# A change to a kernel

A Trainium2 kernel in raw Bass. Each change is traced through the code before it is run; then its result is given, and at the end why.

## The inputs

From the reference program:

~~~python
D_MODEL = 1024
BATCH = 1
SEQ = 128
DEPTH = 2
DEC_BATCH = 1
DEC_SEQ = 256
PAST_LEN = 128
GRID_W = 64
N_EVEN = (DEPTH + 1) // 2
N_ODD = DEPTH // 2
D_A = D_MODEL // 2
D_B = D_MODEL // 2
B_GROUPS = 4
CHUNK = 128
D_EVEN_IN = 3 * D_A + 2 * D_B
D_C = D_MODEL // 4
C_GROUPS = 4
C_GW = D_C // C_GROUPS
N_HEADS = 12
QK_NOPE = 64
QK_ROPE = 32
V_DIM = 64
Q_LORA = 384
KV_LORA = 256
D_ODD_IN = D_C + Q_LORA + KV_LORA + QK_ROPE
ROPE_BASE = 10000.0
Q_BLOCK = 128
N_GROUPS_MOE = 4
EXPERTS_PER_GROUP = 4
N_EXPERTS = N_GROUPS_MOE * EXPERTS_PER_GROUP
TOP_K = 2
D_EXPERT = 256
EPS = 1e-6
MOD_SCALE = 0.5
kernel_name = "hybrid_diffusion_prefix_step"
~~~

The reference program's inputs, by name, type and shape:

~~~text
x_prompt: float32 [1, 128, 1024]
x_sample: float32 [1, 256, 1024]
cache_ckv: float32 [1, 1, 128, 256]
cache_kpe: float32 [1, 1, 128, 32]
c: float32 [1, 1024]
c_ctx: float32 [1024]
mod_w: float32 [2, 1024, 6144]
mod_b: float32 [2, 6144]
norm1_g: float32 [2, 1024]
norm2_g: float32 [2, 1024]
ev_w_in: float32 [1, 1024, 2560]
ev_conv_w: float32 [1, 3, 512]
ev_sgu_norm_g: float32 [1, 512]
ev_sgu_w: float32 [1, 4, 128, 128]
ev_sgu_b: float32 [1, 4, 128]
ev_w_out: float32 [1, 1024, 1024]
od_w_in: float32 [1, 1024, 928]
od_q_norm_g: float32 [1, 384]
od_w_uq: float32 [1, 384, 1152]
od_kv_norm_g: float32 [1, 256]
od_w_ukv: float32 [1, 256, 1536]
od_w_out: float32 [1, 1024, 1024]
moe_wg: float32 [2, 1024, 4]
moe_bg: float32 [2, 4]
moe_we: float32 [2, 1024, 4, 4]
moe_be: float32 [2, 4, 4]
moe_w1: float32 [2, 16, 1024, 256]
moe_w3: float32 [2, 16, 1024, 256]
moe_w2: float32 [2, 16, 256, 1024]
final_norm_g: float32 [1024]
~~~

## The kernel

This version passes the check below. Parts that the changes do not touch are left out, as marked.

~~~python
from contextlib import ExitStack
# ... lines 2 to 7 stand in the diff
P = 128
D = 1024
DC = D // P
TILES = 3
T = TILES * P
# ... lines 13 to 17 left out
Z_Q, Z_KV, Z_PE, Z_END = DCF, DCF + QL, DCF + QL + KVL, DCF + QL + KVL + ROPE
# ... lines 19 to 29 stand in the diff
            ev_w_in, ev_conv_w, ev_sgu_norm_g, ev_sgu_w, ev_sgu_b, ev_w_out, od_w_in, od_q_norm_g,
# ... lines 31 to 38 stand in the diff
                sems[name] = ctx.enter_context(nc.semaphore(name))
# ... lines 40 to 50 stand in the diff
        xn = sb("xn", [P, TILES, D])
        yT = sb("yT", [P, DC, T])
        mrow = [sb(f"mrow{l}", [P, 3, 512]) for l in range(2)]
        ga = sb("ga", [P, 2, D])
        cst = sb("cst", [P, C_END])
        condraw = sb("condraw", [P, 2, DC])
        cs32 = sb("cs32", [P, DC, 32])
        modcol = [sb(f"modcol{l}", [P, 3, DC, 2, 2]) for l in range(2)]
        scg = [sb(f"scg{l}", [P, 2, DC, 2]) for l in range(2)]
        gcol = sb("gcol", [P, 2, 2, DC])
        minus_half = sb("minus_half", [P, 1])
        ss = sb("ss", [P, 2 * TILES])
        rstd = sb("rstd", [P, 2 * TILES])
        convw = sb("convw", [P, 3, 4])
        sgug = sb("sgug", [P, 4])
        qg = sb("qg", [P, 3])
# ... lines 67 to 78 stand in the diff
        pr = scratch(1920, 384)
        cv = scratch(2304, 384)
        sguw = scratch(2688, 512).rearrange("p (g n) -> p g n", g=4)
# ... lines 82 to 98 left out
        pinv = scratch(9832, 3, OB)
        ktmp = scratch(9840, 64, OB).rearrange("p (k n) -> p k n", k=4)
        qnT = hT[:, 0:3, :]
# ... lines 102 to 111 stand in the diff
        def probs(t):
            return pr_s[:, (0, P, P + T)[t]:(P, P + T, P + 2 * T)[t]]
# ... lines 114 to 124 stand in the diff
            cursor[0] = s0 + n
# ... lines 126 to 132 stand in the diff
            loads.append((s0, src, shape, waits))
        def mod_items(l, i, limit=NSLOT):
# ... lines 135 to 138 left out
        def expert_places(l):
# ... lines 140 to 146 stand in the diff
            s0 = landed[name][0]
            return pool[:, s0 * SLOT:s0 * SLOT + a * b].rearrange("p (a b) -> p a b", a=a)
        mod_items(0, 0)
        for name, at, used in (("v", 2048, ("v_mm", 3)), ("gate_c", 512, ("conv_mm", 4)), ("xa", 1024, ("conv_mm", 4)),
                               ("gate_b", 0, ("conv_mm", 4)), ("u", 1536, ("sgu_mm", 4))):
# ... lines 152 to 157 left out
        places = [expert_places(0)]
# ... lines 159 to 172 left out
        def arrived(eng, name):
            s0, value = landed[name]
            eng.wait_ge(S(f"slot{s0}"), value)
        class Chain:
            def __init__(self, eng, name):
                self.eng, self.sem, self.n, self.turn, self.per = eng, S(name), 0, None, 0
            def link(self, ins):
                self.n += 1
                ins.then_inc(self.sem, 1)
                self.eng.wait_ge(self.sem, self.n if self.turn is None else self.turn * self.per + self.n)
# ... lines 183 to 187 left out
        def norm_columns(l, w):
            i, v = ((0, 0), (1, 1))[w]
# ... lines 190 to 205 stand in the diff
                s, w = 3 * u + k, (moe_w1, moe_w3, moe_w2)[k]
                sp.dma_start(pool[:, s * SLOT:(s + 1) * SLOT],
                             w[l, bass.ds(e, 1)].rearrange("a (p c) n -> p (a c n)", p=P)).then_inc(S(f"slot{s}"), 16)
            def experts(l):
# ... lines 210 to 229 stand in the diff
            for n in range(split, len(loads)):
# ... lines 231 to 233 left out
        def _(gps):
            for l in range(2):
                nc.gpsimd.memset(mrow[l][:, :, :], 0.0).then_inc(S("rows_zero"), 1)
            nc.gpsimd.memset(cs32[:, :, :], 0.0).then_inc(S("cs32_zero"), 1)
            ch = Chain(gps, "gps_chain")
            ch.link(nc.gpsimd.memset(minus_half[:, :], -0.5))
            def root(name, n, at, width):
                gps.wait_ge(S(name + "_ss"), n)
# ... lines 242 to 253 stand in the diff
                root("qc", t + 1, t, QL)
# ... lines 255 to 260 stand in the diff
        def _(act):
            a_ = nc.scalar
            ch = Chain(act, "act_chain")
            def row(src, n):
# ... lines 265 to 272 left out
            for dst, src in early:
                act.dma_start(dst, src).then_inc(S("early"), 16)
# ... lines 275 to 291 left out
            for dst, src in late:
                act.dma_start(dst, src).then_inc(S("late"), 16)
# ... lines 294 to 296 left out
            def squares(name, ready, dst, src, out):
                act.wait_ge(S(ready[0]), ready[1])
                a_.activation(dst, src, ACT.Square, accum_out=out).then_inc(S(name + "_ss"), 1)
# ... lines 300 to 311 left out
            def router_exps(l):
                act.wait_ge(*L(l, "gdiff", 1))
# ... lines 314 to 336 stand in the diff
                    a_.activation(ga[:, n // 2, (n % 2) * 512:(n % 2 + 1) * 512], ps[:, 6 + n % 2, :], ACT.Copy) \
# ... lines 338 to 340 left out
            a_.activation(cs32[:, :, 0:2], condraw[:, :, :].rearrange("p r c -> p c r"), ACT.Silu).then_inc(S("cs32"), 1)
            norm_squares("early", 16 * N_EARLY)
            norm_evacuate(0, 0)
            for t in range(TILES):
                squares("v", ("v_mm", t + 1), vn[:, t, :], ps[:, t, :], ss[:, 3 + t:4 + t])
            for j in range(4):
                act.wait_ge(S("conv_mm"), j + 1)
                if j:
                    act.wait_ge(S("gated"), j)
                a_.activation(gcs, ps[:, (3, 6)[j % 2], 0:T], ACT.Copy).then_inc(S("gate_c"), 1)
            act.wait_ge(S("sgu_tr"), 1)
            a_.activation(sguT, ps[:, 1, :].rearrange("p (g n) -> p g n", g=4), ACT.Copy).then_inc(S("sguT"), 1)
# ... lines 353 to 358 stand in the diff
            norm_squares("x2", 0)
            norm_evacuate(1, 0)
            for t in range(TILES):
                act.wait_ge(S("z_mm"), 2 * t + 2)
                ch.link(a_.activation(z[:, t, 512:Z_END], ps[:, 2 * t + 1, 0:Z_END - 512], ACT.Copy))
                act.sem_inc(S("z_high"), 1)
# ... lines 365 to 369 left out
            for cc in range(3):
                act.wait_ge(S("qn_tr"), cc + 1)
                a_.activation(qnT[:, cc, :], ps[:, cc, 0:T], ACT.Copy, scale=qg[:, cc:cc + 1]).then_inc(S("qnT"), 1)
# ... lines 373 to 377 left out
            for h in range(NH):
                act.wait_ge(S("k_mm"), h + 1)
                a_.activation(kT[0:NOPE, h % 2, :], ps[0:NOPE, 0, :], ACT.Copy).then_inc(S("kT"), 1)
                act.wait_ge(S("nmax"), h + 1)
                for t in range(TILES):
                    s_ap, p_ap = scores(t), probs(t)
                    ins = a_.activation(p_ap, s_ap, ACT.Exp, bias=nmax[:, t:t + 1], scale=SCALE,
                                        accum_out=psum_of[:, t:t + 1])
                ins.then_inc(S("probs"), 1)
# ... lines 387 to 392 stand in the diff
            gate_rows(1, 1)
            norm_squares("x2", TILES)
# ... lines 395 to 401 left out
        def _(dve):
            v_ = nc.vector
            ch = Chain(dve, "dve_chain")
            link = ch.link
            def mod_round(l, i):
# ... lines 407 to 409 left out
                v_.tensor_tensor(mrow[l][:, i, :], ps[:, 7, :], mrow[l][:, i, :], ALU.add).then_inc(S("mod_row"), 1)
                dve.wait_ge(*L(3 * l + i, "mod_cmm", 1))
                link(v_.tensor_copy(modcol[l][:, i].rearrange("p c v r -> p (c v r)"), ps[:, 6, 0:4 * DC]))
                dve.sem_inc(S("mod_col"), 1)
# ... lines 414 to 418 left out
            def normalise(k):
                for t in range(TILES):
                    dve.wait_ge(*L(k, "norm_root", t + 1))
                    v_.tensor_scalar(xn[:, t, :], x[:, t, :], rstd[:, t:t + 1], None, ALU.mult).then_inc(S("norm_xn"), 1)
# ... lines 423 to 431 left out
            def project_out(l):
                dve.wait_ge(*L(2 * l + 0, "gate_rows", 4))
                for t in range(TILES):
# ... lines 435 to 438 left out
                    v_.tensor_tensor(x[:, t, :], x[:, t, :], xn[:, t, :], ALU.add).then_inc(S("x1"), 1)
            def first_of(dst, values, top):
                b = (P, TILES, 4)
                link(v_.tensor_tensor(R["cand"], values, top.broadcast_to(b), ALU.is_equal))
                link(v_.tensor_tensor(R["cand"], R["cand"], first.broadcast_to(b), ALU.mult))
                link(v_.tensor_reduce(R["cmax"], R["cand"], AX, ALU.max))
                link(v_.tensor_tensor(dst, R["cand"], R["cmax"].broadcast_to(b), ALU.is_equal))
            def router(l):
                b, b44 = (P, TILES, 4), (P, TILES, 4, 4)
                dve.wait_ge(*L(l, "router_mm", 1))
                link(v_.tensor_tensor(R["logits"], ps[:, 6, 0:TILES * 20].rearrange("p (t n) -> p t n", t=TILES),
                                      rb[:, l, :].unsqueeze(1).broadcast_to((P, TILES, 20)), ALU.add))
                glog, elog = R["logits"][:, :, 0:NG], R["logits"][:, :, NG:].rearrange("p t (g e) -> p t g e", g=NG)
                link(v_.tensor_reduce(R["gmax"], glog, AX, ALU.max))
                v_.tensor_tensor(R["gdiff"], glog, R["gmax"].broadcast_to(b), ALU.subtract).then_inc(S("gdiff"), 1)
# ... lines 454 to 460 left out
                v_.tensor_tensor(R["ediff"], R["top2"], R["top1"], ALU.subtract).then_inc(S("ediff"), 1)
                first_of(R["hot2"], R["rest"], R["top2"])
                dve.wait_ge(*L(l, "gexp", 1))
                link(v_.tensor_reduce(R["gsum"], R["gexp"], AX, ALU.add))
                dve.wait_ge(*L(l, "eexp", 1))
# ... lines 466 to 501 stand in the diff
            norm_evacuate(0, 0)
            for t in range(TILES):
                dve.wait_ge(S("v_root"), t + 1)
                v_.tensor_scalar(vn[:, t, :], ps[:, t, :], rstd[:, 3 + t:4 + t], None, ALU.mult).then_inc(S("vn"), 1)
            dve.wait_ge(S("late"), 16 * (N_LATE + 4))
            for j in range(4):
# ... lines 508 to 512 left out
                dve.sem_inc(S("gated"), 1)
# ... lines 514 to 519 left out
                v_.tensor_tensor(yT[:, j, :], cv, ps[:, b2, 0:T], ALU.mult).then_inc(S("y_conv"), 1)
            for g in range(4):
# ... lines 522 to 527 left out
                dve.sem_inc(S("y_sgu"), 1)
            mod_round(0, 1)
            project_out(0)
# ... lines 531 to 537 stand in the diff
            normalise(2)
# ... lines 539 to 542 left out
            for t in range(TILES):
                dve.wait_ge(S("qc_root"), t + 1)
                v_.tensor_scalar(z[:, t, Z_Q:Z_KV], z[:, t, Z_Q:Z_KV], rstd[:, t:t + 1], None, ALU.mult).then_inc(S("qn"), 1)
# ... lines 546 to 548 left out
            def rotate(dst, src, t, tmp):
                shape = tuple(src.shape[:-2]) + (8,)
# ... lines 551 to 570 left out
            dve.sem_inc(S("kpe"), 1)
# ... lines 572 to 602 left out
            dve.sem_inc(S("q_rot"), 1)
            for kt in range(4):
                dve.wait_ge(S("v2_mm"), kt + 1)
                v_.tensor_copy(vv[:, kt, :], bank2((6, 3)[kt % 2], NH * VD)).then_inc(S("vv"), 1)
            def head_probs_out(h):
# ... lines 608 to 612 left out
                v_.tensor_copy(prT, bank2(4, 7 * P)).then_inc(S("pT"), 1)
            def head_out(h):
                dve.wait_ge(S("o_mm"), h + 1)
                v_.tensor_tensor(o[:, :, h * VD:(h + 1) * VD], ps[:, 6 + h % 2, 0:3 * VD].rearrange("p (t n) -> p t n", t=3),
                                 pinv.unsqueeze(2).broadcast_to((P, 3, VD)), ALU.mult).then_inc(S("o_out"), 1)
            dve.wait_ge(S("new_kv"), 32)
            for h in range(NH):
                dve.wait_ge(S("qT_tr"), h + 1)
                v_.tensor_copy(qT[0:QH, h % 2, :], ps[0:QH, 1, 0:T]).then_inc(S("qT"), 1)
# ... lines 622 to 627 left out
                v_.tensor_scalar(nmax, nmax, -SCALE, None, ALU.mult).then_inc(S("nmax"), 1)
# ... lines 629 to 637 left out
            project_out(1)
# ... lines 639 to 645 stand in the diff
            for t in range(TILES):
# ... lines 647 to 650 left out
        def _(pe):
            mm, tr = nc.tensor.matmul, nc.tensor.transpose
# ... lines 653 to 673 left out
            def wait_hT(l, w, n=TILES):
                pe.wait_ge(*L(2 * l + w, "norm_hT_act", n))
                pe.wait_ge(*L(2 * l + w, "norm_hT_dve", n))
            def gate_rows(l, k):
                i, v = ((1, 0), (2, 1))[k]
                for n in range(4):
                    r, half = n // 2, n % 2
                    if n >= 2:
                        pe.wait_ge(*L(2 * l + k, "gate_rows", n - 1))
                    at = 64 * v + 32 * half + r
                    mm(ps[:, 6 + n % 2, :], ident[:, at:at + 1].broadcast_to((P, P)), mrow[l][:, i, :], start=True, stop=True) \
                        .then_inc(S("gate_rows_mm"), 1)
            def project_out(l, parts):
                for t in range(TILES):
                    for n in range(2):
                        for k in range(DC):
                            ins = mm(ps[:, 2 * t + n, :], yT[:, k, t * P:(t + 1) * P],
                                     weight(parts[k // 4], 4, D)[:, k % 4, n * 512:n * 512 + 512], start=k == 0, stop=k == DC - 1)
                        ins.then_inc(S("out_mm"), 1)
            def router(l):
                pe.wait_ge(S("late"), 16 * (N_LATE + 4))
                wait_hT(l, 1)
                for t in range(TILES):
                    for at, w, n in ((0, wg, NG), (NG, we, NE)):
                        for cc in range(DC):
# ... lines 699 to 748 stand in the diff
            wait_hT(0, 0)
# ... lines 750 to 773 left out
            for g in range(4):
                bs, bu = (1, 4)[g % 2], (2, 3)[g % 2]
# ... lines 776 to 793 left out
            pe.wait_ge(*L(0, "gate_rows", 4))
# ... lines 795 to 801 stand in the diff
            mod_round(1, 0)
# ... lines 803 to 831 left out
            for cc in range(2):
                for kt in range(4):
                    src = ckv[:, cc::2] if kt == 1 else z[:, (0, None, 1, 2)[kt], Z_KV + cc:Z_PE:2]
# ... lines 835 to 924 left out
            pe.wait_ge(*L(2, "gate_rows", 4))
# ... lines 926 to 932 stand in the diff
    import numpy as np
    out = np.zeros((P, C_END), np.float64)
# ... lines 935 to 937 left out
    for at, n, tiles in ((C_CS1, P, 1), (C_CS2, 2 * P, 2)):
# ... lines 939 to 949 left out
    for t in range(2):
        tok = t * P + p
        for k, pos in enumerate((tok // GRID_W, tok % GRID_W)):
# ... lines 953 to 959 stand in the diff
       "od_w_uq", "od_kv_norm_g", "od_w_ukv", "od_w_out", "moe_wg", "moe_bg", "moe_we", "moe_be", "moe_w1",
# ... lines 961 to 974 left out
    for i, shape in enumerate(OUTS):
# ... lines 976 to 979 left out
~~~

## The check

Each version is built for the chip and then run in the instruction-level simulator with its race detector on. The run must end, and the outputs must be finite and agree with the reference within bounds. A version can fail by a data race, a semaphore race, a deadlock, NaN or inf, wrong values, a read of memory that it has not written, or a refusal by the build. The simulator fills memory that was never written with NaN and refuses most reads of bytes that still belong to an earlier tile. The race detector takes semaphore waits and drains, with what follows from them, as order. Queue order serves between TensorE's matmuls and transposes, except in the row-tile case below; on another engine it does not order a compute instruction's write after an earlier compute instruction's read, whatever the distance. It also counts as data races, when nothing orders them, two engines on one PSUM bank and 32-partition quadrant, reads included; two matmuls from different row tiles of one tiling mode into one bank and quadrant; and two Pool instructions in which different Q7 cores both read or both write the same 16 partitions, the cores being counted from each operand's start partition. A wait on an engine's compute instruction covers its earlier compute instructions. Most reads of SBUF or PSUM bytes last written under another tensor's name are refused, padding included.

## Change 1, to the kernel above

~~~diff
--- before.py
+++ after.py
@@ -2,6 +2,7 @@
 import concourse.bass as bass
 from concourse import mybir
 F32 = mybir.dt.float32
+I32 = mybir.dt.int32
 ALU = mybir.AluOpType
 ACT = mybir.ActivationFunctionType
 AX = mybir.AxisListType.X
@@ -19,11 +20,16 @@
 NE, NG, EPG, DE = 16, 4, 4, 256
 SLOT = 2048
 NSLOT = 12
-UNROLL = 4
-TURNS = NE // UNROLL
+HALF = P // 2
+PAIRS = NE // 2
+UNROLL = 2
+TURNS = PAIRS // UNROLL
+STEPS = PAIRS + (2 * T - PAIRS) // HALF + 1
+T_CUM, T_ALL, T_ROUNDS, T_END = 0, 8, 9, 17
 SCALE = float(QH) ** -0.5
 NEG = -3.0e38
-C_ID, C_CS1, C_CS2, C_CC, C_COS, C_SIN, C_FIRST, C_END = 0, 128, 384, 1408, 1664, 1696, 1728, 1732
+C_ID, C_CS1, C_CS2, C_CC, C_COS, C_SIN, C_FIRST = 0, 128, 384, 1408, 1664, 1696, 1728
+C_TRI, C_IOTA, C_TOK, C_HALF, C_ONE, C_END = 1732, 1860, 1988, 1991, 2007, 2008
 def cond_of(tile):
     return 0 if tile == 0 else 1
 def program(nc, x_prompt, x_sample, cache_ckv, cache_kpe, c, c_ctx, mod_w, mod_b, norm1_g, norm2_g,
@@ -31,8 +37,8 @@
             od_w_uq, od_kv_norm_g, od_w_ukv, od_w_out, moe_wg, moe_bg, moe_we, moe_be, moe_w1,
             moe_w3, moe_w2, final_norm_g, consts, y_prompt, y_sample, new_ckv, new_kpe):
     with ExitStack() as ctx:
-        def sb(name, shape):
-            return ctx.enter_context(nc.sbuf_tensor(name, shape, F32))
+        def sb(name, shape, dtype=F32):
+            return ctx.enter_context(nc.sbuf_tensor(name, shape, dtype))
         sems = {}
         def S(name):
             if name not in sems:
@@ -40,11 +46,12 @@
             return sems[name]
         TIMES = dict(mod_mm=1, mod_row=1, mod_cmm=1, mod_col=1, norm_root=3, norm_xn=3, norm_tr=3, norm_hT_act=3,
                      norm_hT_dve=3, norm_cols=1, gate_rows=4, gate_rows_mm=4, out_mm=6, x1=3, x2=3, router_mm=1,
-                     gdiff=1, gexp=1, ediff=1, eexp=1, up_mm=48, silu=48, hid=50, hid_tr=48, hidT=50, down_mm=48, acc=50)
+                     gdiff=1, gexp=1, ediff=1, eexp=1, h_tr=3, h_act=3, h_dve=3, mask=1, rank_mm=1, table=1, onehot=1,
+                     meta_mm=1, meta=1, pairs_done=1, y_rows=6 * 16)
         def L(k, name, n):
             return S(name), TIMES[name] * k + n
         RING = NSLOT * SLOT
-        pool = sb("pool", [P, RING + 8192])
+        pool = sb("pool", [P, RING + 8112])
         SCR = RING
         x = sb("x", [P, TILES, D])
         hT = sb("hT", [P, DC, T])
@@ -67,12 +74,16 @@
         wg = sb("wg", [P, 2, DC, NG])
         we = sb("we", [P, 2, DC, NE])
         rb = sb("rb", [P, 2, NG + NE])
-        gates = sb("gates", [P, TILES, NE])
-        rt = sb("rt", [P, 240])
+        idx = sb("idx", [P, STEPS], I32)
+        idx_now = sb("idx_now", [P, 1], I32)
+        slot_of = sb("slot_of", [P, 2 * TILES], I32)
+        table = sb("table", [P, T_END], I32)
+        h_rows = nc.dram_tensor("h_rows", (T, D), F32, kind="Internal").ap()
+        y_rows = nc.dram_tensor("y_rows", (STEPS * P, D), F32, kind="Internal").ap()
         ps = ctx.enter_context(nc.psum_tensor("ps", [P, 8, 512], F32))
         ident = cst[:, C_ID:C_ID + P]
         def scratch(at, n, base=SCR):
-            assert base + at + n <= RING + 8192
+            assert base + at + n <= RING + 8112
             return pool[:, base + at:base + at + n]
         vn = scratch(0, 1536).rearrange("p (t n) -> p t n", t=3)
         gcs = scratch(1536, 384)
@@ -102,10 +113,15 @@
         kvT = hT[:, 3:6, :].rearrange("p a b -> p (a b)")[:, 0:1024].rearrange("p (c n) -> p c n", c=2)
         fmid = [hT[:, :, :].rearrange("p a b -> p (a b)")[:, 2304:3072].rearrange("p (k n) -> p k n", k=2), qT]
         vv = xn[:, :, :].rearrange("p a b -> p (a b)").rearrange("p (t n) -> p t n", t=4)
-        acc = scratch(0, 3072).rearrange("p (t n) -> p t n", t=3)
-        sil = scratch(3072, 512).rearrange("p (b n) -> p b n", b=2)
-        hid = scratch(3584, 512).rearrange("p (b n) -> p b n", b=2)
-        hidT = scratch(4096, 512).rearrange("p (b c n) -> p b c n", b=2, c=2)
+        xg = scratch(0, D)
+        hTe = scratch(D, D)
+        ys = scratch(2 * D, D)
+        sil = scratch(3072, DE)
+        hid = scratch(3328, DE)
+        hidT = scratch(3584, DE).rearrange("p (c n) -> p c n", c=2)
+        rt = scratch(3840, 1800)
+        gate_in = scratch(5700, STEPS)
+        yg = [yT[:, :, :].rearrange("p a b -> p (a b)"), scratch(0, 3 * D)]
         finalg = scratch(6144, 1024)
         def scores(t):
             return (ps[:, 2, 0:P], ps[:, 2, P:512], ps[:, 3, 0:T])[t]
@@ -114,11 +130,18 @@
         R, at = {}, 0
         for name, n in (("logits", 20), ("gmax", 1), ("gdiff", 4), ("gexp", 4), ("cand", 4), ("cmax", 1), ("ghot", 4),
                         ("esel4", 16), ("esel", 4), ("top1", 1), ("hot1", 4), ("rest", 4), ("top2", 1), ("ediff", 1),
-                        ("hot2", 4), ("eexp", 1), ("gsum", 1), ("den", 1), ("w1", 1), ("w2", 1)):
+                        ("hot2", 4), ("eexp", 1), ("gsum", 1), ("den", 1), ("w1", 1), ("w2", 1), ("weights", 2),
+                        ("hot", 32), ("mask", 16), ("prod", 32), ("rank", 2), ("before", 2), ("half", 2), ("round", 2),
+                        ("step", 2), ("place", 2), ("row", 2), ("steps_hot", 2 * STEPS), ("steps_rhs", 4 * STEPS)):
             R[name] = rt[:, at:at + TILES * n].rearrange("p (t n) -> p t n", t=TILES)
             at += TILES * n
+        assert at + 6 * P <= 1800
+        place_hot = rt[:, at:at + 6 * P].rearrange("p (t k n) -> p t k n", t=TILES, k=2)
         R["esel4"] = R["esel4"].rearrange("p t (g e) -> p t g e", g=NG)
-        first = cst[:, C_FIRST:C_END].unsqueeze(1)
+        hot = R["hot"].rearrange("p t (k n) -> p t k n", k=2)
+        prod = R["prod"].rearrange("p t (k n) -> p t k n", k=2)
+        pairs = scratch(5740, 5 * PAIRS).rearrange("p (m q) -> p m q", m=5)
+        first = cst[:, C_FIRST:C_TRI].unsqueeze(1)
         landed, loads, owner, count, cursor = {}, [], {}, [0] * NSLOT, [0]
         def item(name, n, src, shape, used, limit=NSLOT):
             s0 = cursor[0] if cursor[0] + n <= limit else 0
@@ -126,7 +149,7 @@
             waits = {}
             for s in range(s0, s0 + n):
                 if s in owner:
-                    waits[owner[s][0]] = max(waits.get(owner[s][0], 0), owner[s][1])
+                    waits[owner[s][:-1]] = max(waits.get(owner[s][:-1], 0), owner[s][-1])
                 owner[s] = used
             count[s0] += 1
             landed[name] = (s0, 16 * count[s0])
@@ -140,7 +163,7 @@
             waits, before = [owner.get(s) for s in range(NSLOT)], list(count)
             for s in range(NSLOT):
                 count[s] += TURNS
-                owner[s] = ("down_mm", TILES * NE * (l + 1))
+                owner[s] = ("pair", l, T_CUM + PAIRS - 1 if s < NSLOT // 2 else T_ALL)
             cursor[0] = 0
             return waits, before
         def weight(name, a, b):
@@ -190,16 +213,26 @@
             return (lambda c, r: scg[l][:, w, c, r:r + 1]), (lambda c, r: modcol[l][:, i, c, v, r:r + 1])
         def bank2(b, n):
             return ps[:, b:b + 2, :].rearrange("p b n -> p (b n)")[:, 0:n]
+        def token_half(t, half):
+            return xn[:, t, half * 512:half * 512 + 512]
         N_EARLY, N_LATE = 9, 17
         HT_ACT = 4
-        STEPS = TILES * UNROLL
         block = ctx.enter_context(nc.Block())
         @block.sync
         def _(sp):
+            def steps_until(l, entry):
+                return sp.value_load(table[0:1, entry], min_val=1, max_val=STEPS)
+            def wait_used(key, v):
+                if key[0] == "pair":
+                    sp.wait_ge(*L(key[1], "table", 1))
+                    sp.wait_ge(S(f"L{key[1]}_down_mm"), steps_until(key[1], slice(v, v + 1)))
+                    sp.nop()
+                else:
+                    sp.wait_ge(S(key[0]), v)
             def load(n):
                 s0, src, (a, b), waits = loads[n]
                 for k, v in waits.items():
-                    sp.wait_ge(S(k), v)
+                    wait_used(k, v)
                 sp.dma_start(pool[:, s0 * SLOT:s0 * SLOT + a * b].rearrange("p (a b) -> p a b", a=a), src) \
                     .then_inc(S(f"slot{s0}"), 16)
             def expert_load(l, k, e, u):
@@ -210,20 +243,24 @@
                 waited = {}
                 for s in range(NSLOT):
                     if places[l][0][s]:
-                        k, v = places[l][0][s]
-                        if waited.get(k, 0) < v:
-                            sp.wait_ge(S(k), v)
-                            waited[k] = v
+                        *k, v = places[l][0][s]
+                        if waited.get(tuple(k), 0) < v:
+                            wait_used(k, v)
+                            waited[tuple(k)] = v
                     expert_load(l, s % 3, s // 3, s // 3)
+                sp.wait_ge(*L(l, "table", 1))
                 with sp.Fori(1, TURNS) as i:
                     for u in range(UNROLL):
-                        sp.wait_ge(*L(l, "up_mm", i * STEPS + (TILES * (u + 1) - STEPS)))
+                        steps = steps_until(l, bass.ds(i * UNROLL + (u + 1 - UNROLL), 1))
+                        sp.wait_ge(S(f"L{l}_up_mm"), steps)
                         sp.nop()
-                        expert_load(l, 0, i * UNROLL + u, u)
-                        expert_load(l, 1, i * UNROLL + u, u)
-                        sp.wait_ge(*L(l, "down_mm", i * STEPS + (TILES * (u + 1) - STEPS)))
+                        for e in range(2):
+                            expert_load(l, 0, i * 2 * UNROLL + (2 * u + e), 2 * u + e)
+                            expert_load(l, 1, i * 2 * UNROLL + (2 * u + e), 2 * u + e)
+                        sp.wait_ge(S(f"L{l}_down_mm"), steps)
                         sp.nop()
-                        expert_load(l, 2, i * UNROLL + u, u)
+                        for e in range(2):
+                            expert_load(l, 2, i * 2 * UNROLL + (2 * u + e), 2 * u + e)
             for n in range(split):
                 load(n)
             experts(0)
@@ -242,12 +279,37 @@
                 ch.link(nc.gpsimd.tensor_scalar(rstd[:, at:at + 1], ss[:, at:at + 1], 1.0 / width, EPS, ALU.mult, ALU.add))
                 nc.gpsimd.tensor_tensor(rstd[:, at:at + 1], rstd[:, at:at + 1], minus_half[:, :], ALU.pow) \
                     .then_inc(S(name + "_root"), 1)
+            def tokens_in_out(l):
+                def gather(index):
+                    nc.gpsimd.indirect_dma_start(out=xg, out_offset=None, in_=h_rows[:, :],
+                                                 in_offset=bass.IndirectOffsetOnAxis(ap=index, axis=0)) \
+                        .then_inc(S(f"L{l}_gathered"), 16)
+                gps.wait_ge(*L(l, "meta", 1))
+                gps.wait_ge(S(f"L{l}_stored"), 16)
+                gather(idx[:, 0:1])
+                n = gps.value_load(table[0:1, T_ALL:T_ALL + 1], min_val=PAIRS, max_val=STEPS - 1)
+                with gps.Fori(1, n + 1) as j:
+                    gps.wait_ge(S(f"L{l}_x_tr"), j)
+                    gps.nop()
+                    nc.gpsimd.tensor_copy(idx_now[:, :], idx[:, bass.ds(j, 1)]).then_inc(S(f"L{l}_idx_now"), 1)
+                    gps.wait_ge(S(f"L{l}_idx_now"), j)
+                    gps.nop()
+                    gather(idx_now[:, 0:1])
+                gps.wait_ge(S(f"L{l}_stored"), n * 16 + 16)
+                gps.nop()
+                for t in range(TILES):
+                    for k in range(2):
+                        nc.gpsimd.indirect_dma_start(out=yg[k][:, t * D:(t + 1) * D], out_offset=None, in_=y_rows[:, :],
+                                                     in_offset=bass.IndirectOffsetOnAxis(
+                                                         ap=slot_of[:, 2 * t + k:2 * t + k + 1], axis=0)) \
+                            .then_inc(S("y_rows"), 16)
             for t in range(TILES):
                 root("norm", t + 1, t, D)
             for t in range(TILES):
                 root("v", t + 1, 3 + t, 512)
             for t in range(TILES):
                 root("norm", TILES + t + 1, t, D)
+            tokens_in_out(0)
             for t in range(TILES):
                 root("norm", 2 * TILES + t + 1, t, D)
             for t in range(TILES):
@@ -255,6 +317,7 @@
                 root("kvc", t + 1, 3 + t, KVL)
             for t in range(TILES):
                 root("norm", 3 * TILES + t + 1, t, D)
+            tokens_in_out(1)
             for t in range(TILES):
                 root("norm", 4 * TILES + t + 1, t, D)
         @block.scalar
@@ -314,23 +377,30 @@
                 a_.activation(R["gexp"], R["gdiff"], ACT.Exp).then_inc(S("gexp"), 1)
                 act.wait_ge(*L(l, "ediff", 1))
                 a_.activation(R["eexp"], R["ediff"], ACT.Exp).then_inc(S("eexp"), 1)
+            def by_tokens(l):
+                for t in range(TILES):
+                    act.wait_ge(*L(l, "h_tr", t + 1))
+                    a_.activation(token_half(t, 0), ps[:, 2 * t, :], ACT.Copy) \
+                        .then_inc(S("h_act"), 1)
+                act.wait_ge(*L(l, "h_act", 3))
+                act.wait_ge(*L(l, "h_dve", 3))
+                act.dma_start(h_rows.rearrange("(t p) d -> p t d", p=P), xn[:, :, :]).then_inc(S(f"L{l}_stored"), 16)
             def experts(l):
-                def silu(n, b):
-                    act.wait_ge(*L(l, "up_mm", n + 1))
-                    a_.activation(sil[:, b, :], ps[:, b, 0:DE], ACT.Silu).then_inc(S("silu"), 1)
-                def hidT_copy(n, b):
-                    act.wait_ge(*L(l, "hid_tr", n + 1))
-                    a_.activation(hidT[:, b], ps[:, 2 + b, 0:DE].rearrange("p (c n) -> p c n", c=2), ACT.Copy) \
-                        .then_inc(S("hidT"), 1)
-                act.wait_ge(*L(l, "eexp", 1))
-                for _ in range(2):
-                    act.sem_inc(S("hidT"), 1)
-                with act.Fori(0, TURNS) as i:
-                    for s in range(STEPS):
-                        silu(i * STEPS + s, s % 2)
-                        if s:
-                            hidT_copy(i * STEPS + s - 1, (s - 1) % 2)
-                    hidT_copy(i * STEPS + STEPS - 1, (STEPS - 1) % 2)
+                def turned_tokens(j):
+                    act.wait_ge(S(f"L{l}_x_tr"), j + 1)
+                    a_.activation(hTe[:, 0:512], ps[:, 2, :], ACT.Copy).then_inc(S(f"L{l}_hTe_act"), 1)
+                turned_tokens(0)
+                n = act.value_load(table[0:1, T_ALL:T_ALL + 1], min_val=PAIRS, max_val=STEPS - 1)
+                with act.Fori(0, n) as j:
+                    act.wait_ge(S(f"L{l}_up_mm"), j + 1)
+                    a_.activation(sil, ps[:, 0, 0:DE], ACT.Silu).then_inc(S(f"L{l}_silu"), 1)
+                    turned_tokens(j + 1)
+                    act.wait_ge(S(f"L{l}_hid_tr"), j + 1)
+                    a_.activation(hidT, ps[:, 1, 0:DE].rearrange("p (c n) -> p c n", c=2), ACT.Copy) \
+                        .then_inc(S(f"L{l}_hidT"), 1)
+                    act.wait_ge(S(f"L{l}_ys"), j + 2)
+                    act.nop()
+                    act.dma_start(y_rows[bass.ds(j * P, P), :], ys).then_inc(S(f"L{l}_stored"), 16)
             def gate_rows(l, k):
                 for n in range(4):
                     act.wait_ge(*L(2 * l + k, "gate_rows_mm", n + 1))
@@ -353,6 +423,7 @@
             gate_rows(0, 0)
             norm_squares("x1", 0)
             norm_evacuate(0, 1)
+            by_tokens(0)
             router_exps(0)
             experts(0)
             gate_rows(0, 1)
@@ -387,6 +458,7 @@
             gate_rows(1, 0)
             norm_squares("x1", TILES)
             norm_evacuate(1, 1)
+            by_tokens(1)
             router_exps(1)
             experts(1)
             act.dma_start(finalg, row(final_norm_g, D)).then_inc(S("finalg"), 16)
@@ -466,36 +538,87 @@
                 link(v_.scalar_tensor_tensor(R["den"], R["eexp"], 1.0, R["gsum"], ALU.add, ALU.mult))
                 link(v_.reciprocal(R["w1"], R["den"]))
                 link(v_.tensor_tensor(R["w2"], R["w1"], R["eexp"], ALU.mult))
-                link(v_.tensor_tensor(R["hot1"], R["hot1"], R["w1"].broadcast_to(b), ALU.mult))
-                link(v_.tensor_tensor(R["hot2"], R["hot2"], R["w2"].broadcast_to(b), ALU.mult))
-                link(v_.tensor_tensor(R["hot1"], R["hot1"], R["hot2"], ALU.add))
-                link(v_.tensor_tensor(gates[:, :, :].rearrange("p t (g e) -> p t g e", g=NG),
-                                      R["ghot"].unsqueeze(3).broadcast_to(b44),
-                                      R["hot1"].unsqueeze(2).broadcast_to(b44), ALU.mult))
+                link(v_.tensor_copy(R["weights"][:, :, 0:1], R["w1"]))
+                link(v_.tensor_copy(R["weights"][:, :, 1:2], R["w2"]))
+            def place_tokens(l):
+                b44, b2n = (P, TILES, 4, 4), (P, TILES, 2, NE)
+                for k, name in enumerate(("hot1", "hot2")):
+                    link(v_.tensor_tensor(hot[:, :, k].rearrange("p t (g e) -> p t g e", g=NG),
+                                          R["ghot"].unsqueeze(3).broadcast_to(b44), R[name].unsqueeze(2).broadcast_to(b44), ALU.mult))
+                v_.tensor_tensor(R["mask"], hot[:, :, 0], hot[:, :, 1], ALU.add).then_inc(S("mask"), 1)
+                dve.wait_ge(*L(l, "rank_mm", 1))
+                most, rounds, s1, s2, s3 = (pairs[:, m, :] for m in range(5))
+                link(v_.tensor_reduce(most, ps[:, 7, 48:64].rearrange("p (q e) -> p q e", e=2), AX, ALU.max))
+                link(v_.tensor_scalar(rounds, most, float(HALF), 1.0, ALU.is_gt, ALU.add))
+                for m in range(2, T // HALF):
+                    link(v_.scalar_tensor_tensor(rounds, most, float(m * HALF), rounds, ALU.is_gt, ALU.add))
+                for src, dst, d in ((rounds, s1, 1), (s1, s2, 2), (s2, s3, 4)):
+                    v_.tensor_copy(dst[:, 0:d], src[:, 0:d])
+                    link(v_.tensor_tensor(dst[:, d:], src[:, d:], src[:, 0:PAIRS - d], ALU.add))
+                link(v_.tensor_tensor(s1, s3, rounds, ALU.subtract))
+                v_.tensor_copy(table[:, T_CUM:T_CUM + PAIRS], s1)
+                v_.tensor_copy(table[:, T_ROUNDS:T_END], rounds)
+                v_.tensor_copy(table[:, T_ALL:T_ALL + 1], s3[:, PAIRS - 1:PAIRS]).then_inc(S("table"), 1)
+                for name, of in (("rank", ps[:, 7, 0:48].rearrange("p (t n) -> p t n", t=TILES).unsqueeze(2).broadcast_to(b2n)),
+                                 ("half", cst[:, C_HALF:C_HALF + NE].unsqueeze(1).unsqueeze(1).broadcast_to(b2n))):
+                    link(v_.tensor_tensor(prod, hot, of, ALU.mult))
+                    link(v_.tensor_reduce(R[name], prod, AX, ALU.add))
+                for e in range(2):
+                    link(v_.tensor_tensor(prod.rearrange("p t k (q e) -> p t k q e", e=2)[:, :, :, :, e].rearrange("p t k q -> p (t k) q"),
+                                          hot.rearrange("p t k (q e) -> p t k q e", e=2)[:, :, :, :, e].rearrange("p t k q -> p (t k) q"),
+                                          s1.unsqueeze(1).broadcast_to((P, 2 * TILES, PAIRS)), ALU.mult))
+                link(v_.tensor_reduce(R["before"], prod, AX, ALU.add))
+                link(v_.tensor_scalar(R["round"], R["rank"], float(HALF), None, ALU.is_ge))
+                for m in range(2, T // HALF):
+                    link(v_.scalar_tensor_tensor(R["round"], R["rank"], float(m * HALF), R["round"], ALU.is_ge, ALU.add))
+                link(v_.tensor_tensor(R["step"], R["before"], R["round"], ALU.add))
+                link(v_.scalar_tensor_tensor(R["place"], R["round"], -float(HALF), R["rank"], ALU.mult, ALU.add))
+                link(v_.tensor_tensor(R["place"], R["place"], R["half"], ALU.add))
+                link(v_.scalar_tensor_tensor(R["row"], R["step"], float(P), R["place"], ALU.mult, ALU.add))
+                v_.tensor_copy(slot_of[:, :].rearrange("p (t k) -> p t k", k=2), R["row"])
+                link(v_.tensor_tensor(place_hot, cst[:, C_IOTA:C_IOTA + P].unsqueeze(1).unsqueeze(1).broadcast_to((P, TILES, 2, P)),
+                                      R["place"].unsqueeze(3).broadcast_to((P, TILES, 2, P)), ALU.is_equal))
+                bs = (P, TILES, 2, STEPS)
+                steps_hot = R["steps_hot"].rearrange("p t (k n) -> p t k n", k=2)
+                rhs = R["steps_rhs"].rearrange("p t (v k n) -> p t v k n", v=2, k=2)
+                link(v_.tensor_tensor(steps_hot, cst[:, C_IOTA:C_IOTA + STEPS].unsqueeze(1).unsqueeze(1).broadcast_to(bs),
+                                      R["step"].unsqueeze(3).broadcast_to(bs), ALU.is_equal))
+                link(v_.tensor_tensor(rhs[:, :, 0], steps_hot,
+                                      cst[:, C_TOK:C_TOK + TILES].unsqueeze(2).unsqueeze(3).broadcast_to(bs), ALU.mult))
+                v_.tensor_tensor(rhs[:, :, 1], steps_hot, R["weights"].unsqueeze(3).broadcast_to(bs), ALU.mult) \
+                    .then_inc(S("onehot"), 1)
+                dve.wait_ge(*L(l, "meta_mm", 1))
+                v_.tensor_copy(idx[:, :], ps[:, 6, 0:STEPS])
+                link(v_.tensor_copy(gate_in, ps[:, 6, STEPS:2 * STEPS]))
+                dve.sem_inc(S("meta"), 1)
+            def by_tokens(l):
+                for t in range(TILES):
+                    dve.wait_ge(*L(l, "h_tr", t + 1))
+                    v_.tensor_copy(token_half(t, 1), ps[:, 2 * t + 1, :]) \
+                        .then_inc(S("h_dve"), 1)
             def experts(l):
-                link(v_.memset(acc, 0.0))
-                for _ in range(2):
-                    dve.sem_inc(S("hid"), 1)
-                    dve.sem_inc(S("acc"), 1)
-                def gated_hidden(n, e, t, b):
-                    dve.wait_ge(*L(l, "silu", n + 1))
-                    v_.scalar_tensor_tensor(hid[:, b, :], ps[:, b, DE:2 * DE], gates[:, t, bass.ds(e, 1)], sil[:, b, :],
-                                            ALU.mult, ALU.mult).then_inc(S("hid"), 1)
-                def accumulate(n, t, b):
-                    dve.wait_ge(*L(l, "down_mm", n + 1))
-                    v_.tensor_tensor(acc[:, t, :], bank2(4 + 2 * b, D), acc[:, t, :], ALU.add).then_inc(S("acc"), 1)
-                with dve.Fori(0, TURNS) as i:
-                    for s in range(STEPS):
-                        gated_hidden(i * STEPS + s, i * UNROLL + s // TILES, s % TILES, s % 2)
-                        if s >= 2:
-                            accumulate(i * STEPS + s - 2, (s - 2) % TILES, s % 2)
-                    for s in (STEPS - 2, STEPS - 1):
-                        accumulate(i * STEPS + s, s % TILES, s % 2)
+                def turned_tokens(j):
+                    dve.wait_ge(S(f"L{l}_x_tr"), j + 1)
+                    v_.tensor_copy(hTe[:, 512:D], ps[:, 3, :]).then_inc(S(f"L{l}_hTe_dve"), 1)
+                turned_tokens(0)
+                dve.sem_inc(S(f"L{l}_ys"), 1)
+                n = dve.value_load(table[0:1, T_ALL:T_ALL + 1], min_val=PAIRS, max_val=STEPS - 1)
+                with dve.Fori(0, n) as j:
+                    dve.wait_ge(S(f"L{l}_silu"), j + 1)
+                    v_.scalar_tensor_tensor(hid, ps[:, 0, DE:2 * DE], gate_in[:, bass.ds(j, 1)], sil, ALU.mult, ALU.mult) \
+                        .then_inc(S(f"L{l}_hid"), 1)
+                    turned_tokens(j + 1)
+                    dve.wait_ge(S(f"L{l}_down_mm"), j + 1)
+                    dve.wait_ge(S(f"L{l}_stored"), j * 16 + 16)
+                    v_.tensor_copy(ys, bank2(4, D)).then_inc(S(f"L{l}_ys"), 1)
             def experts_out(l):
                 dve.wait_ge(*L(2 * l + 1, "gate_rows", 4))
-                for t in range(TILES):
-                    link(v_.tensor_tensor(acc[:, t, :], acc[:, t, :], ga[:, cond_of(t), :], ALU.mult))
-                    v_.tensor_tensor(x[:, t, :], x[:, t, :], acc[:, t, :], ALU.add).then_inc(S("x2"), 1)
+                dve.wait_ge(*L(l, "y_rows", 6 * 16))
+                for t in range(TILES):
+                    a, b = (yg[k][:, t * D:(t + 1) * D] for k in range(2))
+                    link(v_.tensor_tensor(a, a, b, ALU.add))
+                    link(v_.tensor_tensor(a, a, ga[:, cond_of(t), :], ALU.mult))
+                    v_.tensor_tensor(x[:, t, :], x[:, t, :], a, ALU.add).then_inc(S("x2"), 1)
             dve.wait_ge(S("early"), 16 * N_EARLY)
             normalise(0)
             mod_round(0, 0)
@@ -531,7 +654,9 @@
             mod_round(0, 2)
             normalise(1)
             norm_evacuate(0, 1)
+            by_tokens(0)
             router(0)
+            place_tokens(0)
             experts(0)
             experts_out(0)
             mod_round(1, 0)
@@ -639,7 +764,9 @@
             mod_round(1, 2)
             normalise(3)
             norm_evacuate(1, 1)
+            by_tokens(1)
             router(1)
+            place_tokens(1)
             experts(1)
             experts_out(1)
             dve.wait_ge(S("finalg"), 16)
@@ -699,50 +826,72 @@
                             ins = mm(ps[:, 6, 20 * t + at:20 * t + at + n], hT[:, cc, t * P:(t + 1) * P], w[:, l, cc, :],
                                      start=cc == 0, stop=cc == DC - 1)
                 ins.then_inc(S("router_mm"), 1)
+            def by_tokens(l):
+                for t in range(TILES):
+                    for cc in range(DC):
+                        ins = tr(bank2(2 * t, D)[:, cc * P:(cc + 1) * P], hT[:, cc, t * P:(t + 1) * P], ident)
+                    ins.then_inc(S("h_tr"), 1)
+            def place_tokens(l):
+                pe.wait_ge(*L(l, "mask", 1))
+                ones = cst[:, C_ONE:C_ONE + 1].broadcast_to((P, P))
+                for t in range(TILES + 1):
+                    for s in range(min(t + 1, TILES)):
+                        ins = mm(ps[:, 7, NE * t:NE * (t + 1)], cst[:, C_TRI:C_TRI + P] if s == t else ones, R["mask"][:, s, :],
+                                 start=s == 0, stop=s == min(t, TILES - 1))
+                ins.then_inc(S("rank_mm"), 1)
+                pe.wait_ge(*L(l, "onehot", 1))
+                rhs = R["steps_rhs"].rearrange("p t (v k n) -> p t v k n", v=2, k=2)
+                for t in range(TILES):
+                    for k in range(2):
+                        ins = mm(ps[:, 6, 0:2 * STEPS], place_hot[:, t, k, :], rhs[:, t, :, k, :],
+                                 start=(t, k) == (0, 0), stop=(t, k) == (TILES - 1, 1))
+                ins.then_inc(S("meta_mm"), 1)
             def experts(l):
                 before = places[l][1]
-                def arrived_expert(i, s):
-                    pe.wait_ge(S(f"slot{s}"), i * 16 + 16 * (before[s] + 1))
-                def up(i, s):
-                    u, t, b = s // TILES, s % TILES, s % 2
-                    if t == 0:
-                        arrived_expert(i, 3 * u)
-                        arrived_expert(i, 3 * u + 1)
-                    w13 = pool[:, 3 * u * SLOT:(3 * u + 2) * SLOT].rearrange("p (k c n) -> p k c n", k=2, c=DC)
-                    pe.wait_ge(*L(l, "hid", i * STEPS + s + 1))
+                def turn_tokens(j):
+                    pe.wait_ge(S(f"L{l}_gathered"), j * 16 + 16)
                     for cc in range(DC):
-                        ins = mm(ps[:, b, :], hT[:, cc, t * P:(t + 1) * P], w13[:, :, cc, :], start=cc == 0, stop=cc == DC - 1)
-                    ins.then_inc(S("up_mm"), 1)
-                def turn_hidden(i, s):
-                    b = s % 2
-                    pe.wait_ge(*L(l, "hid", i * STEPS + s + 3))
-                    pe.wait_ge(*L(l, "hidT", i * STEPS + s + 1))
+                        ins = tr(bank2(2, D)[:, cc * P:(cc + 1) * P], xg[:, cc * P:(cc + 1) * P], ident)
+                    ins.then_inc(S(f"L{l}_x_tr"), 1)
+                def step(j, u):
+                    w13 = [pool[:, 3 * (2 * u + e) * SLOT:(3 * (2 * u + e) + 2) * SLOT]
+                           .rearrange("p (k c n) -> p k c n", k=2, c=DC) for e in range(2)]
+                    w2 = [pool[:, (3 * (2 * u + e) + 2) * SLOT:3 * (2 * u + e + 1) * SLOT]
+                          .rearrange("p (c n) -> p c n", c=2) for e in range(2)]
+                    halves = [slice(e * HALF, (e + 1) * HALF) for e in range(2)]
+                    pe.wait_ge(S(f"L{l}_hTe_act"), j + 1)
+                    pe.wait_ge(S(f"L{l}_hTe_dve"), j + 1)
+                    for cc in range(DC):
+                        for e, m in enumerate(halves):
+                            ins = mm(ps[m, 0, :], hTe.rearrange("p (c n) -> p c n", c=DC)[:, cc, m], w13[e][:, :, cc, :],
+                                     start=cc == 0, stop=cc == DC - 1)
+                    ins.then_inc(S(f"L{l}_up_mm"), 1)
+                    turn_tokens(j + 1)
+                    pe.wait_ge(S(f"L{l}_hid"), j + 1)
                     for cc in range(2):
-                        ins = tr(ps[:, 2 + b, cc * P:(cc + 1) * P], hid[:, b, cc::2], ident)
-                    ins.then_inc(S("hid_tr"), 1)
-                def down(i, s):
-                    u, t, b = s // TILES, s % TILES, s % 2
-                    if t == 0:
-                        arrived_expert(i, 3 * u + 2)
-                    w2 = pool[:, (3 * u + 2) * SLOT:(3 * u + 3) * SLOT].rearrange("p (c n) -> p c n", c=2)
-                    pe.wait_ge(*L(l, "hidT", i * STEPS + s + 3))
-                    pe.wait_ge(*L(l, "acc", i * STEPS + s + 1))
+                        ins = tr(ps[:, 1, cc * P:(cc + 1) * P], hid[:, cc::2], ident)
+                    ins.then_inc(S(f"L{l}_hid_tr"), 1)
+                    pe.wait_ge(S(f"L{l}_hidT"), j + 1)
+                    pe.wait_ge(S(f"L{l}_ys"), j + 1)
                     for n in range(2):
                         for cc in range(2):
-                            ins = mm(ps[:, 4 + 2 * b + n, :], hidT[:, b, cc, :], w2[:, cc, n * 512:n * 512 + 512],
-                                     start=cc == 0, stop=cc == 1)
-                    ins.then_inc(S("down_mm"), 1)
+                            for e, m in enumerate(halves):
+                                ins = mm(ps[m, 4 + n, :], hidT[:, cc, m], w2[e][:, cc, n * 512:n * 512 + 512],
+                                         start=cc == 0, stop=cc == 1)
+                    ins.then_inc(S(f"L{l}_down_mm"), 1)
+                turn_tokens(0)
                 with pe.Fori(0, TURNS) as i:
-                    for s in range(STEPS):
-                        up(i, s)
-                        if s >= 1:
-                            turn_hidden(i, s - 1)
-                        if s >= 2:
-                            down(i, s - 2)
-                    turn_hidden(i, STEPS - 1)
-                    down(i, STEPS - 2)
-                    down(i, STEPS - 1)
-                pe.wait_ge(*L(l, "acc", TILES * NE + 2))
+                    for u in range(UNROLL):
+                        for s in range(6 * u, 6 * u + 6):
+                            pe.wait_ge(S(f"slot{s}"), i * 16 + 16 * (before[s] + 1))
+                        pe.nop()
+                        so_far = pe.value_load(table[0:1, bass.ds(i * UNROLL + (T_CUM + u), 1)], min_val=0, max_val=STEPS)
+                        rounds = pe.value_load(table[0:1, bass.ds(i * UNROLL + (T_ROUNDS + u), 1)], min_val=1, max_val=T // HALF)
+                        with pe.Fori(0, rounds) as r:
+                            step(so_far + r, u)
+                n = pe.value_load(table[0:1, T_ALL:T_ALL + 1], min_val=PAIRS, max_val=STEPS)
+                pe.wait_ge(S(f"L{l}_ys"), n + 1)
+                pe.nop()
             pe.wait_ge(S("cs32"), 1)
             mod_round(0, 0)
             norm_transposes(0, 0)
@@ -795,7 +944,9 @@
             mod_round(0, 2)
             norm_transposes(0, 1)
             pe.wait_ge(*L(2, "mod_col", 1))
+            by_tokens(0)
             router(0)
+            place_tokens(0)
             experts(0)
             gate_rows(0, 1)
             pe.wait_ge(*L(1, "gate_rows", 4))
@@ -926,7 +1077,9 @@
             mod_round(1, 2)
             norm_transposes(1, 1)
             pe.wait_ge(*L(5, "mod_col", 1))
+            by_tokens(1)
             router(1)
+            place_tokens(1)
             experts(1)
             gate_rows(1, 1)
 def constants():
@@ -953,7 +1106,12 @@
             ang = (pos.astype(np.float32)[:, None] * inv[None, :]).astype(np.float32)
             out[:, C_COS + 16 * t + 8 * k:C_COS + 16 * t + 8 * k + 8] = np.cos(ang)
             out[:, C_SIN + 16 * t + 8 * k:C_SIN + 16 * t + 8 * k + 8] = np.sin(ang)
-    out[:, C_FIRST:C_END] = np.arange(4, 0, -1)
+    out[:, C_FIRST:C_TRI] = np.arange(4, 0, -1)
+    out[:, C_TRI:C_IOTA] = p[:, None] < p[None, :]
+    out[:, C_IOTA:C_TOK] = p
+    out[:, C_TOK:C_HALF] = p[:, None] + P * np.arange(TILES)
+    out[:, C_HALF:C_ONE] = HALF * (np.arange(NE) % 2)
+    out[:, C_ONE] = 1
     return out.astype(np.float32)
 INS = ["x_prompt", "x_sample", "cache_ckv", "cache_kpe", "c", "c_ctx", "mod_w", "mod_b", "norm1_g", "norm2_g",
        "ev_w_in", "ev_conv_w", "ev_sgu_norm_g", "ev_sgu_w", "ev_sgu_b", "ev_w_out", "od_w_in", "od_q_norm_g",
~~~

### Trace

1. Hunks, in order.
   - I32, pair constants and wider `cst` columns are added. STEPS = 8 + 760//64 + 1 = 20.
   - `sb` takes a dtype, and TIMES gains h_tr, h_act, h_dve, mask, table, meta and y_rows.
   - The pool shrinks to RING+8112.
   - `idx`, `idx_now`, `slot_of` and `table` (SBUF, int32) and `h_rows`, `y_rows` (DRAM) replace `gates`.
   - Scratch is re-cut: xg, hTe, ys, sil, hid, hidT, rt, gate_in, pairs.
   - Slot owners become ("pair", l, entry).
   - SP waits on register values. Pool gathers tokens.
   - ACT and DVE gain by_tokens and a register-bound step loop. DVE also gains place_tokens.
   - PE gains by_tokens (banks 0-5), place_tokens (banks 7 and 6) and half-tile steps (banks 0 to 5).
   - `constants` fills the new columns.

2. Scratch extents. The R widths sum to 75 + 216 = 291, times 3 is 873. Adding 768 gives 1641, within 1800. rt ends at 5640, gate_in covers 5700-5720, pairs 5740-5780, and finalg 6144-7168, below 8112. Nothing overlaps. yg[1] covers 0-3072, which is exactly xg, hTe and ys.

3. Can the step count overflow? Each pair has at least one round, and 768 assignments give at most 8 + 11 = 19 rounds. `table[T_ALL]` is then at most 19. The Pool loop runs j = 1..n and reads `idx[:, 19]` at most, inside 20 columns. The final extra column has no placed token, so its index is 0, a legal row.

4. Rank arithmetic. C_TRI has p < m, so the matmul for t counts earlier tokens in its tile, and `ones` adds the earlier tiles. Group t=3 sums all three tiles into columns 48:64. Groups run one after another in bank 7 with `start` on each first matmul, so a cleared bit disturbs no open group. place = rank - 64·round + 64·(e%2), and row = 128·step + place. The halves agree with `halves` in `step`.

5. SP loop. At i=1, u=0 the entry is 1 (steps before pair 1), so pair 0 is finished and slots 0-5 are free. At i=2, u=1 it is entry 4, covering pair 3. At i=3, u=1 it is entry 6, covering pair 5. Experts are i*4 + 2u + e, at most 15. Final owners are entry 7 for slots 0-5 (pair 6 done) and T_ALL = 8 for slots 6-11. Both are right, and taking the maximum of 7 and 8 under one key picks the later one.

6. Step loop, j=0.
   - Pool gathers column 0 (gathered=16), and PE transposes into banks 2 and 3 (x_tr=1).
   - ACT and DVE fill hTe. PE does `up` into bank 0 (up_mm=1).
   - ACT does silu, then DVE reads bank 0 after `silu`.
   - PE `turn_tokens(1)` writes banks 2 and 3 only after hTe_act=1 and hTe_dve=1.
   - Down waits hidT=1 and ys=1. DVE waits down_mm=1 and stored=16, then ys=2. ACT waits ys 2 and stores.

   At j=5, DVE waits stored 96, which is h_rows plus five stores, so ys is free. At the last step j=n-1, PE turns tokens n, matching Pool's n+1 gathers, and its end wait `ys >= n+1` is met. No wait lacks its increment.

7. Is `idx_now` overwritten while a gather reads it? The copy at j follows x_tr >= j, and that transpose waited for gathered 16·j, so the earlier gather has landed. The copy's own completion is also waited for before the next gather.

8. Column tiles. `ps[m, 0, :]` for m=0:64 and 64:128 shares one bank, but in different quadrants and with the same row tile. The PSUM page of the Trainium skill says zero regions are per bank and quadrant, so the interleaved starts do not clear each other's bits.

9. Table reads. ACT and DVE load T_ALL after x_tr 1, which follows gathered, meta and so the table writes. PE has waited onehot. SP waits table. Each read has its writer before it.

10. Now the added PE block: 
    `tr(bank2(2 * t, D)[:, cc * P:(cc + 1) * P], hT[:, cc, t * P:(t + 1) * P], ident)`. Which wait covers the write of hT? `by_tokens` in PE contains no wait at all. Its caller runs `mod_round(0, 2)`, `norm_transposes(0, 1)`, `pe.wait_ge(*L(2, "mod_col", 1))`, `by_tokens(0)`, `router(0)`. The hT wait, `wait_hT(l, 1)`, sits inside `router`, after the new reads.

11. Does the mod_col wait cover it? Its value is 3, incremented by DVE in `mod_round(0, 2)`. DVE order is `mod_round(0, 2)`, `normalise(1)`, `norm_evacuate(0, 1)`, `by_tokens(0)`. The increment precedes the evacuation that writes hT, so it orders nothing about it. ACT's share of hT, counted in norm_hT_act, is even less related.

12. Could norm_transposes provide the order? Its body is left out. It must produce the PSUM tiles that `norm_evacuate` reads, increments norm_tr, and can at most wait for evacuations of earlier tiles to reuse banks. Tile 2's hT is written after the last transpose's increment, so only a wait after that increment would cover it. The printed users put this wait outside: `wait_hT(0, 0)` in the main line, and `wait_hT(l, 1)` in router with value 3·(2l+1)+3, which is 6 for layer 0. With t=2, the new transposes read `hT[:, cc, 256:384]` while ACT and DVE may still be writing it.

13. The same place has a second side. The new transposes overwrite banks 0-5, and banks that norm_evacuate still reads may be among them; the norm banks are not printed. Two engines on one bank and quadrant would be another race. PE queue order reaches neither ACT nor DVE. For layer 1, `pe.wait_ge(*L(5, "mod_col", 1))` has the same shape and the same gap.

14. Do the h_tr consumers close it? DVE and ACT run their by_tokens after their own norm_evacuate, but they wait on PE, so the order runs the wrong way for the hT read. Nothing makes PE wait for them.

15. Weighing. Index arithmetic, slot reuse, the step pipeline and scratch all close on printed lines. The unguarded read of hT in PE by_tokens is met first, in layer 0, on every schedule. Bytes of hT were written before (attention-free layer 0 input), so stale finite data rather than unwritten memory would be read, and the detector should name it first. The only escape is an unseen trailing wait in norm_transposes, which the wait in router makes unlikely. The forecast is a data race on hT between the PE transposes and the ACT/DVE evacuation.

Verdict before the run: it fails with a data race (chance of passing: 14 in 100).

### Result

The version failed with a data race.

~~~text
RaceCondition: Single-core race (core 0)
READ(hT) without proper synchronization with prior op WRITE(hT) which is Activation instruction #78, but this READ is only synchronized with Activation instructions through #77.
Prior Instruction I-718 : ACT Activation wait:S[norm_tr]>=4 out=[dt.float32@hT_set:[[3072, 128], [1, 128]]] in=[dt.float32@ps_set:[[4096, 128], [1, 128]], dt.float32@modcol0_set+34:[[96, 128], [1, 1]], dt.float32@scg0_set+16:[[32, 128], [1, 1]], 0] func=ActivationFunctionType.Identity 
Current Instruction I-2444 :  PE Matmult wait:S[mod_col]>=3 out=[dt.float32@ps_set:[[4096, 128], [1, 128]]] in=[dt.float32@cst_set:[[2008, 128], [1, 128]], dt.float32@hT_set:[[3072, 128], [1, 128]]] start_tensor_calc=True stop_tensor_calc=True is_transpose=True tile_size=(128, 128) tile_position=(0, 0) 
~~~

## Trying a fix

Steps 10 to 12 found this fault. Tensor instruction I-2444, the first transpose of `by_tokens(0)`, waits only for mod_col>=3 and reads hT, whose Activation write #78 (I-718) is covered only through #77. `by_tokens` needs `wait_hT(l, 1)` before its transposes, in both layers.

~~~diff
--- before.py
+++ after.py
@@ -828,4 +828,5 @@
                 ins.then_inc(S("router_mm"), 1)
             def by_tokens(l):
+                wait_hT(l, 1)
                 for t in range(TILES):
                     for cc in range(DC):
~~~

The added wait reaches norm_hT_act and norm_hT_dve 6 in layer 0 and 12 in layer 1, after the last hT writes and after the evacuations stop reading banks 0 to 5. ACT and DVE raise both before their own `by_tokens`, so no cycle arises. The expert loop's printed waits close on recount. The risk is a fault that this early stop hid: reuse of scratch whose earlier users are left out, the register-bound waits, or the table. Chance of passing: 72 in 100.

The patched version failed with a data race.

~~~text
RaceCondition: Single-core race (core 0)
WRITE(table) without proper synchronization with prior op READ(table) which is SP_sequencer instruction #161, but this WRITE is only synchronized with SP_sequencer instructions through #150.
Prior Instruction I-285 :  SP TensorLoad wait:S[table]>=1 out=[R[SP_tmp_load_table_284]] in=[dt.int32@table_set+8:[[17, 1], [1, 1]]] 
Current Instruction I-1869 : DVE TensorCopy out=[dt.int32@table_set+8:[[17, 128], [1, 1]]] in=[dt.float32@pool_set+30355:[[32688, 128], [1, 1]]]  update:S[table]++1
~~~

### A second try, on top of the first

The first fault is gone; one that it hid now shows. SP's I-285 loads `table` entry 8, which is `T_ALL`, after table>=1, so for layer 0. DVE's I-1869 writes that entry from pool_set+30355 = 24576+5740+32+7, the last element of `s3`, and must be layer 1's copy. `expert_places` leaves ("pair", 0, T_ALL) on slots 6 to 11, so `wait_used` reads the entry when such a slot is refilled. DVE is ordered through SP #150, the read is #161: the load behind it is likely first used after `place_tokens(1)`. The table is single and nothing returns its release. SP has to report its reads before DVE rewrites. After `experts(l)`'s first loads, every earlier layer's read is past; a second table would cost SBUF.

~~~diff
--- before.py
+++ after.py
@@ -249,4 +249,5 @@
                             waited[tuple(k)] = v
                     expert_load(l, s % 3, s // 3, s // 3)
+                sp.sem_inc(S("table_free"), 1)
                 sp.wait_ge(*L(l, "table", 1))
                 with sp.Fori(1, TURNS) as i:
@@ -557,4 +558,5 @@
                     link(v_.tensor_tensor(dst[:, d:], src[:, d:], src[:, 0:PAIRS - d], ALU.add))
                 link(v_.tensor_tensor(s1, s3, rounds, ALU.subtract))
+                dve.wait_ge(S("table_free"), l + 1)
                 v_.tensor_copy(table[:, T_CUM:T_CUM + PAIRS], s1)
                 v_.tensor_copy(table[:, T_ROUNDS:T_END], rounds)
~~~

SP's second increment follows all its layer 0 table reads, and DVE waits for 2 before the first layer 1 write. The increment precedes SP's own wait for the new table, and the first loads wait only for slot users that PE finishes before `experts(l)` and, in layer 1, for layer 0's `table` increment, so no cycle should form. Both increments come from SP in order. The risks are one more semaphore, left-out load order, and a later race in layer 1 or on the final path. Chance of passing: 77 in 100.

The patched version passed the check.

The pass confirms both added orders for the simulated run; the patched version was not run on a chip. Both faults are cured. The `table_free` wait orders more than needed: it holds DVE until SP has issued the layer's twelve first expert loads, in layer 0 too, where no earlier table read exists. It gives up that overlap. The full `wait_hT(l, 1)` gives up transposing tile by tile and makes the router's copy redundant. Which load followed the late read was a guess at left-out lines.

## Why change 1 failed

For `hT` the deciding rule is that engines run in parallel and synchronise only through semaphores, as the overview page of the Trainium skill says. A wait orders only what precedes its increment. Before the change the first PE reads after this norm were the router's, behind `wait_hT(l, 1)`. A chip could read stale `hT` too (not run).

For `table` the same rule applies in the other direction: a buffer that is rewritten needs its last reader ordered before the writer. SP reads `table` in `wait_used` before it refills a slot, and DVE waited for no signal that the read was over. `table>=1` orders the read after layer 0's write but does not hold back layer 1's. SP could then take layer 1's count for a wait on layer 0's `down_mm`. Before the change the slot waits took their counts from constants and the loop index, and the loop bounds were constants, so no such buffer existed.

The trace in hindsight. The forecast was right about the first fault. Steps 10 and 11 decided it. The message already names the first tile, where step 12 illustrated with t=2.

Step 2 is false: "The R widths sum to 75 + 216 = 291, times 3 is 873" and "1641". The old widths sum to 78, giving 294, 882 and 1650, still within 1800.

Steps 12 and 13 rested partly on the left-out `norm_transposes`. The first result settles that it did not cover this write. The bank conflict suspected in step 13 was never reported; the patched version keeps those banks behind `wait_hT(l, 1)`.

Step 9 checked only that each writer came before its reader. It did not ask whether layer 1's rewrite of the shared `table` came after SP's layer 0 reads. Step 15 is false where it says that slot reuse closes on printed lines: nothing ordered SP's read for a slot refill before the rewrite, which was the second fault.

To carry over. When a new block is put ahead of one on the same engine that reads the same buffer, check whether the wait that guarded the buffer sits inside the later block, and whether any wait before the new read is incremented after the buffer's writes. For any buffer that is rewritten, such as this table in each layer, check also that each engine's last read is ordered before the rewrite.
